# A change to a kernel

A Trainium2 kernel in raw Bass. Each change is traced through the code before it is run; then its result is given, and at the end why.

## The inputs

From the reference program:

~~~python
D_MODEL = 1024
BATCH = 1
SEQ = 512
DEPTH = 2
GRID_W = 64
CTX_LEN = 256
HEAD_DIM = 64
N_Q_HEADS = 8
N_KV_HEADS = 2
Q_GROUP = N_Q_HEADS // N_KV_HEADS
ATTN_W = N_Q_HEADS * HEAD_DIM
KV_W = N_KV_HEADS * HEAD_DIM
POOL_WINDOWS = (2, 4, 8, 16)
N_POOL_GROUPS = len(POOL_WINDOWS)
POOL_W = D_MODEL // 2
POOL_GROUP_W = POOL_W // N_POOL_GROUPS
CONV_W = D_MODEL // 2
CONV_K = 31
N_BRANCHES = 3
Q_END = ATTN_W
K_END = Q_END + KV_W
V_END = K_END + KV_W
P_END = V_END + POOL_W
C_END = P_END + 2 * CONV_W
IN_W = C_END + N_BRANCHES * D_MODEL
D_FF = -(-8 * D_MODEL // (3 * 256)) * 256
Q_BLOCK = 128
ROPE_THETA = 10000.0
EPS = 1e-6
kernel_name = 'hybrid_gqa_pool_conformer_prefix_dit'
_drawn_inputs = setup_inputs
def setup_inputs(seed: int = 0) -> dict:
    key = jax.random.key(seed)
    ks = jax.random.split(key, 32)
    f32 = jnp.float32
    D = D_MODEL
    def nrm(k, shape, scale):
        return jax.random.normal(k, shape, f32) * scale
    return {
        'x': nrm(ks[0], (BATCH, SEQ, D), 1.0),
        'c': nrm(ks[1], (BATCH, D), 1.0),
        'ctx': nrm(ks[2], (BATCH, CTX_LEN, D), 1.0),
        'c_ctx': nrm(ks[3], (D,), 1.0),
        'w_ada': nrm(ks[4], (DEPTH, D, 6 * D), 0.5 * D ** -0.5),
        'b_ada': nrm(ks[5], (DEPTH, 6 * D), 0.01),
        'g_pre1': 1.0 + nrm(ks[6], (DEPTH, D), 0.05),
        'g_post1': 1.0 + nrm(ks[7], (DEPTH, D), 0.05),
        'g_pre2': 1.0 + nrm(ks[8], (DEPTH, D), 0.05),
        'g_post2': 1.0 + nrm(ks[9], (DEPTH, D), 0.05),
        'w_in': nrm(ks[10], (DEPTH, D, IN_W), D ** -0.5),
        'q_norm': 1.0 + nrm(ks[11], (DEPTH, HEAD_DIM), 0.05),
        'k_norm': 1.0 + nrm(ks[12], (DEPTH, HEAD_DIM), 0.05),
        'w_attn_o': nrm(ks[13], (DEPTH, ATTN_W, D), ATTN_W ** -0.5),
        'pool_w': nrm(ks[14], (DEPTH, N_POOL_GROUPS, POOL_GROUP_W, POOL_GROUP_W), POOL_GROUP_W ** -0.5),
        'pool_scale': 1.0 + nrm(ks[15], (DEPTH, POOL_W), 0.05),
        'w_pool_o': nrm(ks[16], (DEPTH, POOL_W, D), POOL_W ** -0.5),
        'conv_dw': nrm(ks[17], (DEPTH, CONV_K, CONV_W), CONV_K ** -0.5),
        'conv_b': nrm(ks[18], (DEPTH, CONV_W), 0.01),
        'conv_ln_g': 1.0 + nrm(ks[19], (DEPTH, CONV_W), 0.05),
        'conv_ln_b': nrm(ks[20], (DEPTH, CONV_W), 0.01),
        'w_conv_o': nrm(ks[21], (DEPTH, CONV_W, D), CONV_W ** -0.5),
        'w_out': nrm(ks[22], (DEPTH, D, D), D ** -0.5),
        'w_ffn_in': nrm(ks[23], (DEPTH, D, 2 * D_FF), D ** -0.5),
        'w_ffn_out': nrm(ks[24], (DEPTH, D_FF, D), D_FF ** -0.5),
    }
def setup_inputs(seed=0):
    import zlib
    import numpy as np
    out = dict(_drawn_inputs(seed))
    spreads = {}
    factors = {'ctx': 4.27,
     'b_ada': 2.752,
     'g_post1': 2.727,
     'g_post2': 2.798,
     'q_norm': 8.0,
     'k_norm': 8.0,
     'pool_scale': 3.311,
     'conv_b': 8.0,
     'conv_ln_g': 4.166,
     'conv_ln_b': 28.013}
    for name, (base, spread) in spreads.items():
        noise = np.random.default_rng([zlib.crc32(name.encode()), seed]).standard_normal(out[name].shape)
        drawn = base * np.exp(spread * noise) if base else spread * noise
        out[name] = __import__('jax').numpy.asarray(drawn.astype(out[name].dtype))
    for name, factor in factors.items():
        out[name] = (out[name] * factor).astype(out[name].dtype)
    return out
~~~

## The kernel

This version passes the check below. Parts that the changes do not touch are left out, as marked.

~~~python
from contextlib import ExitStack
import numpy as np
import concourse.bass as bass
from concourse import mybir
F32 = mybir.dt.float32
F32R = mybir.dt.float32r
ACT = mybir.ActivationFunctionType
ALU = mybir.AluOpType
AX = mybir.AxisListType
P = 128
D = 1024
KT = D // P
CTX, LAT = 256, 512
T = CTX + LAT
LAYERS = 2
# ... lines 16 to 18 left out
EPS = 1e-6
# ... lines 20 to 29 left out
S_KV, S_Q, S_CONV, S_P0, S_POOL, S_P2, S_OUT, S_FF = 0, 4, 8, 16, 32, 56, 72, 80
# ... lines 31 to 36 left out
SLABS = _s
# ... lines 38 to 43 left out
K_ORDER = ((0, 1, 2, 3, 4, 5, 6, 7), (0, 4, 1, 5, 2, 6, 3, 7))
# ... lines 45 to 60 left out
TT = T // P
TOK = {"post1": 0, "post2": 0, "pre1": TT, "pre2": TT, "conv": 2 * TT, "k": 3 * TT, "q": 5 * TT,
# ... lines 63 to 80 left out
def build(nc, io, known):
    noted = {}
# ... lines 83 to 86 left out
        def up(self, *name):
            self.n += 1
            if name:
                assert name not in noted, name
                noted[name] = (self.name, self.n)
            return self.sem, 1
# ... lines 93 to 95 left out
    def seen(*name):
        if name not in known:
            assert not known, name
            return tallies["rounded"].sem, 1
        tally, value = known[name]
        return tallies[tally].sem, value
    ctx = ExitStack()
    with ctx:
# ... lines 104 to 147 left out
        gsq, xgy, gsq_sum, xgy_sum = y_tmp[:, 0:2], y_tmp[:, 2:4], y_tmp[:, 4], y_tmp[:, 5]
# ... lines 149 to 165 left out
        ps = ctx.enter_context(nc.psum_tensor("ps", [P, 8, 512], F32))
        psf = ps[:].rearrange("p b n -> p (b n)")
        A = [psf[:, 0:1024], psf[:, 1024:2048]]
        B = psf[:, 2048:3072]
        O = psf[:, 3072:3584]
        DD = psf[:, 3584:4096]
        OD, ODs = psf[:, 3072:4096], (O, DD)
        def token_sum(kind, c, n):
            c += (2048 if kind in ("post1", "post2", "conv") else 3584 if kind in ("gsq", "xgy") else
                  512 if kind == "pre1" else 3072)
            return psf[:, c:c + n]
# ... lines 177 to 191 left out
        pe_done = Tally("pe_done")
# ... lines 193 to 195 left out
        dve_tmp = Tally("dve_tmp")
        dve_lo = Tally("dve_lo")
        dve_out = Tally("dve_out")
        pool_norm = Tally("pool_norm")
# ... lines 200 to 254 left out
        def q_scale(unit):
            h, q0, nk, q, nq, b = unit
            c = TOK["q"] + (q0 // P + q) * HEADS + h
# ... lines 258 to 269 left out
            return ap.rearrange("p (k c) -> p k c", c=P)[:, :, HD * g:HD * (g + 1)]
        def by_key(ap):
            return ap.rearrange("p (k q) -> p k q", q=P)
        def low_half(b):
# ... lines 274 to 281 stand in the diff
            n = T - lo_of(ly)
            c = {"post1": 2048, "post2": 2048, "pre1": 3072, "pre2": 3072 if ly else 2048}[st]
            return psf[:, c:c + n]
        def product(ly):
# ... lines 286 to 289 left out
        def _(sp):
            total = LAYERS * SLABS
            def spread_inverse_sums(ly):
                lo = lo_of(ly)
                for j in range(BR):
                    sp.wait_ge(*seen("inverse", ly, j))
                    for h in (2 * j, 2 * j + 1):
                        sp.dma_start(io["inv"][ly, h, lo:T].rearrange("(t p) -> p t", p=P),
                                     unit_sum[:, h, lo // P:TT],
# ... lines 299 to 305 left out
            def load(s, blocks):
                if s == SLABS + RING + RAW:
                    for k in range(KT):
                        sp.wait_ge(*seen("x", 0, "post2", k))
                        sp.dma_start(io["xs"][:, k, :], x[:, k, :]).then_inc(x_stored, 16)
                if s % SLABS == S_CONV + 2 + RING:
                    spread_inverse_sums(s // SLABS)
                if s >= RAW:
                    sp.wait_ge(split, s - RAW + 1)
                sp.dma_start(raw[:, s % RAW, 0:blocks * P], io["w"][s][:, 0:blocks * P]).then_inc(
# ... lines 316 to 345 left out
            for k in range(KT):
                if k not in pool_last:
                    sp.wait_ge(*seen("x", 1, "post2", k))
                    sp.dma_start(io["out"][:, k, :], x[:, k, CTX:T]).then_inc(out_stored, 16)
        @block.gpsimd
        def _(pool):
# ... lines 352 to 357 left out
            def x_times(ly, st, lo, j):
# ... lines 359 to 362 left out
                if j >= 2:
                    pool.wait_ge(*seen("vadd", ly, st, j - 2))
# ... lines 365 to 367 left out
            def add_x(ly, st, lo, k):
# ... lines 369 to 372 left out
                nc.gpsimd.tensor_tensor(x[:, k, lo:T], x_old[:, k, lo:T], acc[:, k, lo:T], ALU.add).then_inc(
                    *pool_norm.up("x", ly, st, k))
            def ff_lows():
                pool.wait_ge(*seen("stat", 0, "pre2"))
                pool.wait_ge(*seen("fh", "shift"))
                nc.gpsimd.tensor_tensor(fl[:, :, 0:2], mod[:, 0, 3 * KT:4 * KT, :], fh[:, :, 0:2],
                                        ALU.subtract).then_inc(*pool_norm.up("fl", "shift"))
                for k in range(KT):
                    pool.wait_ge(*seen("fh", k))
                    pool.wait_ge(*seen("ft", k))
                    nc.gpsimd.tensor_tensor(fl[:, k, 2:2 + T], ns[:, k, :], fh[:, k, 2:2 + T],
                                            ALU.subtract).then_inc(*pool_norm.up("fl", k))
            def lows(ly, st, lo, tiles=range(KT)):
                for k in tiles:
                    pool.wait_ge(*seen("hh", ly, st, k))
                    pool.wait_ge(*seen("tb", ly, st, k))
                    nc.gpsimd.tensor_tensor(hl[:, k, lo:T], scaled_tile(k)[:, lo:T], hh[:, k, lo:T],
                                            ALU.subtract).then_inc(*pool_norm.up("hl", ly, st, k))
            split_run(0, 2)
            lows(0, "pre1", 0, range(2))
            split_run(2, RING)
            lows(0, "pre1", 0, range(2, 6))
            split_run(RING, RING + 1)
            lows(0, "pre1", 0, range(6, KT))
            at_s = RING + 1
            for ly in range(LAYERS):
                lo = lo_of(ly)
                split_run(at_s, ly * SLABS + S_CONV + 1 + RING)
                at_s = ly * SLABS + S_CONV + 1 + RING
                us = units(ly)
                for j in range(BR):
                    pool.wait_ge(*seen("free", "pv", ly, us[last_unit(us, j)][5]))
                    pool.wait_ge(inverse_loaded, 16 * (HEADS * ly + 2 * j + 2))
                    nc.gpsimd.tensor_tensor(o_raw[:, j, lo:T], o_raw[:, j, lo:T], inverse_rows(j)[:, lo:T],
                                            ALU.mult).then_inc(*pool_norm.up("o", ly, j))
                for j in range(KT):
                    stop = ly * SLABS + S_OUT + j + RING
                    split_run(at_s, stop)
                    at_s = stop
# ... lines 412 to 417 stand in the diff
                        add_x(1, "post1", lo, k)
                    lows(1, "pre2", lo, K_ORDER[1])
                if ly == 0:
                    for j in range(KT):
# ... lines 422 to 424 left out
                        if j < KT - 1:
                            x_times(ly, "post2", lo, j)
                    split_run(at_s, SLABS + RING)
                    at_s = SLABS + RING
                    for k in pool_adds:
                        add_x(0, "post2", 0, k)
                    lows(1, "pre1", 0, K_ORDER[1])
                    at_s = SLABS + S_Q + 1
                    pool.wait_ge(split, at_s)
                else:
                    split_run(at_s, LAYERS * SLABS)
                    for k in pool_last:
                        add_x(ly, "post2", lo, k)
        @block.tensor
        def _(pe):
# ... lines 440 to 444 left out
            def gemm(out, slabs, xh, xl, cols, k_ready=None, first=0, within={}):
                kt = 0
                n_k = sum(nb for _, nb in slabs)
                for s, nb in slabs:
                    pe.wait_ge(split, s + 1)
                    for b in range(nb):
                        if k_ready is not None:
                            pe.wait_ge(*k_ready(kt))
                        for n, (w, m) in enumerate(((wh, xh), (wh, xl), (wl, xh))):
                            for c0, c1, _ in cols:
                                ins = nc.tensor.matmul(
                                    at(out, c0, c1), w[:, s % RING, b * P:(b + 1) * P], m[:, kt, first + c0:first + c1],
                                    start=(kt == 0 and n == 0), stop=(kt == n_k - 1 and n == 2))
                        kt += 1
# ... lines 459 to 465 stand in the diff
                    steps += [("high", i)] + ([("low", i - 1)] if i else [])
                steps.append(("low", n_k - 1))
                for n_step, (kind, i) in enumerate(steps):
                    sa, sb, b, k = blocks[i]
# ... lines 470 to 477 stand in the diff
                        for n, (w, m) in enumerate(((wh, xh), (wl, xh)) if kind == "high" else ((wh, xl),)):
                            for ap, c0, c1, first_in_bank, last_in_bank in out:
                                ins = nc.tensor.matmul(ap, w[:, s % RING, b * P:(b + 1) * P],
                                                       m[:, k, first + c0:first + c1],
                                                       start=opens and n == 0 and first_in_bank,
                                                       stop=closes and last_in_bank)
                        if kind == "low" and (i == n_k - 1 or blocks[i + 1][0] != sa):
                            ins.then_inc(used, 1)
                    if after is not None:
                        after(kind, k)
            def keep_warm(s, n):
                pe.wait_ge(split, s + 1)
                for _ in range(n):
                    nc.tensor.matmul(psf[:, 512:1024], wh[:, s % RING, 0:P], wh[:, s % RING, 0:512], start=True, stop=True)
            def shift_late(kind, k):
                n = 2 if (kind, k) == ("high", 0) else k + 3 if kind == "low" else KT
# ... lines 494 to 498 left out
            def spread_c():
# ... lines 500 to 503 left out
                ins.then_inc(*pe_done.up("c_spread"))
# ... lines 505 to 513 left out
            def sums(mat, src, cols, need, *name, w="B"):
# ... lines 515 to 518 left out
                ins.then_inc(*pe_done.up(*name))
            def token_sums(src, lo, kind, start=True, stop=True):
                for t in range(lo // P, TT):
                    first, last = t == lo // P, t == TT - 1
                    ins = nc.tensor.matmul(token_sum(kind, TOK[kind] + t, 1), src[:, t * P:(t + 1) * P], ones[:, 0:1],
                                           start=start and first, stop=stop and last)
                return ins
            def head_sums(src, lo, col, per_tile):
                for t in range(lo // P, TT):
                    c = col + t * per_tile
                    ins = nc.tensor.matmul(token_sum("q", c, 2), src[:, t * P:(t + 1) * P],
                                           blk[:, 0:P:HD], start=True, stop=True)
                return ins
            def spread(lo, kind, *name, heads=1, w="B", to=None):
                take(w, "spread", *name)
                pe.wait_ge(*seen("rs", *name))
                rows = P // heads
                for t in range(lo // P, TT):
                    for h in range(heads):
                        c = TOK[kind] + t * heads + h
                        out = at(B if w == "B" else OD, t * P, (t + 1) * P) if to is None else to[:, t * P - lo:(t + 1) * P - lo]
# ... lines 540 to 542 left out
                ins.then_inc(*pe_done.up("spread", *name))
            def t_cols(t):
                return lambda c0, c1: t[:, c0:c1]
            def renorm(ly, st, lo, nxt, s, fill):
                pe.wait_ge(*seen("yadd", ly, st, KT - 2))
                if nxt:
                    pe.wait_ge(*seen("uadd", ly, st, KT - 2))
                token_sums(t3, lo, st, stop=False)
                take(0, "warm", ly, st)
                keep_warm(s, fill[0])
                pe.wait_ge(*seen("ysq", ly, st, KT - 1))
                token_sums(t2, lo, st, start=False).then_inc(*pe_done.up("stat", ly, st))
                noted[("free", "warm", ly, st)] = noted[("stat", ly, st)]
# ... lines 556 to 565 stand in the diff
            pe.wait_ge(const_loaded, 16 * 2)
            pe.wait_ge(*seen("silu"))
            spread_c()
            fill(5, LAT)
            pe.wait_ge(*seen("sq_sum", KT - 1))
            token_sums(scaled_tile(0), 0, "pre1").then_inc(*pe_done.up("stat", 0, "pre1"))
            fill(1, LAT)
            last_use["B"] = last_use["OD"] = ("c_spread",)
            spread(0, "pre1", 0, "pre1", w=1, to=at(A[1], 0, T))
# ... lines 575 to 580 left out
            pe.wait_ge(*seen("free", "spread", 0, "pre1"))
            fill(2, LAT)
            for ly in range(LAYERS):
                s0 = ly * SLABS
                lo = lo_of(ly)
                cols, full = chunks(lo), chunks(0)
                def high_ready(k):
                    return seen("hh", ly, "pre1", k)
                def low_ready(k):
                    return seen("hl", ly, "pre1", k)
# ... lines 591 to 593 left out
                def head_products(n):
# ... lines 595 to 602 left out
                    head_sums(square, c[0][0], col, per).then_inc(*pe_done.up("stat", ly, n))
# ... lines 604 to 615 left out
                ins.then_inc(*pe_done.up("vt", ly))
# ... lines 617 to 627 left out
                def scores(u):
# ... lines 629 to 634 left out
                    pieces = ([(0, 0, CTX, 0), (0, CTX, T, CTX)] if nk == T else
                              [(r, 0, CTX, r * CTX) for r in range(2)])
                    for r, c0, c1, to in pieces:
                        for part in range(2):
                            t0 = q0 + (q + r) * P
# ... lines 640 to 642 left out
                    ins.then_inc(*pe_done.up("scores", ly, u))
                take(1, "cval", ly, 0)
                gemm(A[1], [(s0 + S_CONV + 1, 8)], hh, hl, cols, within={5: lambda: scores(0), 7: lambda: scores(1)})
                def transposes(u):
# ... lines 647 to 650 left out
                    for half in range(2):
# ... lines 652 to 655 left out
                        ins.then_inc(*pe_done.up("pt", ly, u, half))
                    last_use["B"] = ("pt", ly, u, 1)
                def values(u, part, parts):
# ... lines 659 to 673 left out
                    if part == parts - 1:
                        ins.then_inc(*pe_done.up("pv", ly, b))
# ... lines 676 to 705 left out
                for kind, g in POOL_ORDER[:7]:
                    if kind == "u":
# ... lines 708 to 713 left out
                for j in range(KT):
                    if j == 2:
                        sums(ones, lambda c0, c1: cacc[:, 0, c0:c1], cols, ("cysum", ly), "cmu", ly)
                    if j == 4:
                        pe.wait_ge(*seen("cqsum", ly))
                        token_sums(cacc[:, 0, :], lo, "conv").then_inc(*pe_done.up("stat", ly, "conv"))
                    if j == 5:
                        spread(lo, "conv", ly, "conv")
# ... lines 722 to 725 left out
                         None if j else lambda k: seen("ypl", ly, k))
                for j in range(KT):
                    branch(2, ych, ycl, j, lambda k: seen("ycl", ly, k))
                for j in range(KT):
# ... lines 730 to 741 stand in the diff
                f0 = 0
                for g, nf in enumerate(GROUPS):
                    for f in range(f0, f0 + nf):
                        s = s0 + FF_IN[g] + 2 * (f - f0)
                        if f == 0:
                            take(0, "ffa", ly, f)
                            take(1, "ffb", ly, f)
                            if ly == 0:
                                pe.wait_ge(*seen("fh", "shift"))
                                pe.wait_ge(*seen("fl", "shift"))
                                gemm_pair(pair_pieces(ff_cols), [(s, s + 1, k, k) for k in K_ORDER[0]], ff_x,
                                          lambda k: seen("fh", k), lambda k: seen("fl", k), first, spread_late)
                            else:
                                gemm_pair(pair_pieces(ff_cols), [(s, s + 1, k, k) for k in K_ORDER[1]], ff_x,
                                          lambda k: seen("hh", ly, "pre2", k), lambda k: seen("hl", ly, "pre2", k))
                            continue
                        take(0, "ffa", ly, f)
                        gemm(A[0], [(s, 8)], *ff_x, ff_cols, first=first)
                        take(1, "ffb", ly, f)
                        gemm(A[1], [(s + 1, 8)], *ff_x, ff_cols, first=first)
                    s = s0 + FF_OUT[g]
                    for j in range(KT):
                        take(j % 2, "ffo", ly, g, j)
# ... lines 765 to 771 stand in the diff
        @block.scalar
        def _(act):
            nxt = [0]
            total = LAYERS * SLABS
            def rounds(s):
                while nxt[0] <= min(s, total - 1):
                    n = nxt[0]
                    nb = slab_blocks(n % SLABS)
# ... lines 780 to 784 left out
                    nxt[0] += 1
# ... lines 786 to 792 left out
            def first_high():
                act.wait_ge(*seen("spread", 0, "pre1"))
                nc.scalar.activation(t1[:, 0:T], at(A[1], 0, T), ACT.Copy).then_inc(
                    *act_out.up("free", "spread", 0, "pre1"))
# ... lines 797 to 807 left out
                for k in range(KT):
# ... lines 809 to 811 left out
                    modulated(hh[:, k], k, act_hi, "hh", 0, "pre1", k)
                    if k + 1 < KT:
                        shift(k + 1)
                    modulated(scaled_tile(k), k, act_tmp, "tb", 0, "pre1", k)
# ... lines 816 to 818 left out
                nc.scalar.activation(spare[:], ones[:, 0:1], function)
            def ff_high():
                nc.scalar.activation(fh[:, :, 0:2], mod[:, 0, 3 * KT:4 * KT, :], ACT.Copy).then_inc(
                    *act_hi.up("fh", "shift"))
# ... lines 823 to 834 stand in the diff
                act.wait_ge(x_spilled, 16)
                act.wait_ge(*seen("ft", KT - 1))
                nc.scalar.activation(x[:, KT - 1, :], factor(0, "pre2"), ACT.Copy).then_inc(*act_out.up("scale"))
                noted[("free", "spread", 0, "pre2")] = noted[("scale",)]
            def root(kind, n, *name, scale=1.0):
                act.wait_ge(*seen("var", *name))
                buf = token_rs[:, TOK[kind]:TOK[kind] + n]
                nc.scalar.activation(buf, buf, ACT.Sqrt, scale=scale).then_inc(*act_tmp.up("rs", *name))
            def h_high(ly, st, lo, shift):
                for k in K_ORDER[1]:
                    act.wait_ge(*seen("tb" if k in late else "t", ly, st, k))
                    t = scaled_tile(k)
                    if k in late:
                        nc.scalar.activation(hh[:, k, lo:T], t[:, lo:T], ACT.Copy).then_inc(*act_hi.up("hh", ly, st, k))
                        if k == late[0] and st == "pre1":
                            rounds(SLABS + S_Q)
# ... lines 851 to 862 left out
            def y_gain_squares(ly, st, lo, j):
                if j >= 2:
                    act.wait_ge(*seen("uadd", ly, st, j - 2))
                act.wait_ge(*seen("gy", ly, st, j))
                nc.scalar.activation(gsq[:, j % 2, lo:T] if j else at(B, lo, T), acc[:, j, lo:T],
                                     ACT.Square).then_inc(*act_out.up("gsq", ly, st, j))
# ... lines 869 to 885 left out
            for ly in range(LAYERS):
# ... lines 887 to 1086 left out
                for k in range(KT):
                    act.dma_start(xm[:, k, lo:T], (io["x"] if ly == 0 else io["xs"])[:, k, lo:T]).then_inc(
# ... lines 1089 to 1107 left out
                for g, nf in enumerate(GROUPS):
# ... lines 1109 to 1130 left out
                    if g == 2:
                        table_for(ACT.Sqrt)
                        if ly == 0:
                            act.wait_ge(*seen("free", "ffb", ly, FT - 1))
                            act.dma_start(x[:, KT - 1, :], io["xs"][:, KT - 1, :]).then_inc(x_back, 16)
                    for j in range(KT):
                        result_of(s0 + FF_OUT[g] + j)
                        if g == 0:
                            nc.scalar.activation(acc[:, j, lo:T], at(A[j % 2], lo, T), ACT.Copy).then_inc(
                                *act_out.up("free", "ffo", ly, g, j))
                        elif g == 2:
                            act.wait_ge(*seen("free", "ffo", ly, g, j))
                            y_squares(ly, "post2", lo, j, acc[:, j, lo:T], 1.0)
# ... lines 1144 to 1151 stand in the diff
                        act.dma_start(io["out"][:, k, :], x[:, k, CTX:T]).then_inc(out_stored, 16)
                    act.wait_ge(out_stored, 16 * KT)
        @block.vector
        def _(dve):
            v = nc.vector
            def link(ins, tally, *name):
                ins.then_inc(*tally.up(*name))
                dve.wait_ge(*tally.ago())
            def variance(kind, first, cols, n, *name):
                dve.wait_ge(*seen("stat", *name))
                c = TOK[kind] + first
                buf = token_rs[:, c:c + cols]
                link(v.tensor_scalar(buf, token_sum(kind, c, cols), 1.0 / n, EPS, ALU.mult, ALU.add), dve_tmp)
                link(v.reciprocal(buf, buf), dve_tmp, "var", *name)
            def y_add(ly, st, lo, j):
                dve.wait_ge(*seen("ysq", ly, st, j))
                if j:
                    v.tensor_tensor(t3[:, lo:T], t3[:, lo:T], (t1, t2)[j % 2][:, lo:T], ALU.add).then_inc(
                        *dve_tmp.up("yadd", ly, st, j))
                    dve.wait_ge(*dve_tmp.ago())
                else:
                    noted[("yadd", ly, st, 0)] = noted[("ysq", ly, st, 0)]
            def gain_adds(ly, st, lo, j):
                if j == 0:
# ... lines 1176 to 1186 stand in the diff
                out = xgy_sum[:, lo:T] if j >= KT - 2 else at(OD, lo, T)
                link(v.tensor_tensor(out, old, xgy[:, j % 2, lo:T], ALU.add), dve_tmp, "vadd", ly, st, j)
            def last_product(ly, st, lo):
                x_old = xm if st == "post1" else x
                if st == "post1":
                    dve.wait_ge(x_loaded[KT - 1], 16 * (ly + 2))
                else:
                    dve.wait_ge(x_back, 16)
                dve.wait_ge(*seen("gy", ly, st, KT - 1))
                v.tensor_tensor(xgy[:, 1, lo:T], x_old[:, KT - 1, lo:T], acc[:, KT - 1, lo:T], ALU.mult).then_inc(
                    *dve_tmp.up("xgy", ly, st, KT - 1))
            def post_scale(ly, st, lo, k):
                v.tensor_tensor(acc[:, k, lo:T], acc[:, k, lo:T], factor(ly, st), ALU.mult).then_inc(
                    *dve_tmp.up("rt", ly, st, k))
            def next_variance(ly, st, lo, nxt):
                t0 = lo // P
                n = TT - t0
                dve.wait_ge(*seen("stat", *nxt))
# ... lines 1205 to 1217 stand in the diff
                link(v.tensor_tensor(x[:, k, lo:T], xm[:, k, lo:T], product(ly), ALU.add), dve_tmp, "x", ly, "post1", k)
            def residual_in_parts(k):
                for c0, c1, out in product_pieces():
                    v.tensor_tensor(out, acc[:, k, c0:c1], factor(0, "post2")[:, c0:c1], ALU.mult).then_inc(*dve_tmp.up())
                for n, (c0, c1, out) in enumerate(product_pieces()):
                    dve.wait_ge(*dve_tmp.ago(1))
                    ins = v.tensor_tensor(x[:, k, c0:c1], x[:, k, c0:c1], out, ALU.add)
# ... lines 1225 to 1236 stand in the diff
                    dve.wait_ge(*seen("x", ly, st, k))
                    if k in late:
                        for c0, c1, piece in product_pieces() if lo == 0 else [(lo, T, product(ly))]:
                            s = int(c0 < CTX)
                            link(v.scalar_tensor_tensor(
                                out=piece, in0=x[:, k, c0:c1], scalar=gain[:, nxt[0], which, k, s:s + 1],
                                in1=factor(ly, nxt[1])[:, c0 - lo:c1 - lo], op0=ALU.mult, op1=ALU.mult), dve_tmp)
                            ins = v.tensor_scalar(scaled_tile(k)[:, c0:c1], piece, mod[:, nxt[0], shift + k, s:s + 1],
                                                  None, ALU.add)
                            link(ins, dve_tmp, *(("tb", *nxt, k) if c0 == 0 or lo else ()))
                        return
                    for c0, c1, s in chunks(lo):
                        ins = v.scalar_tensor_tensor(
                            out=scaled_tile(k)[:, c0:c1], in0=x[:, k, c0:c1],
                            scalar=gain[:, nxt[0], which, k, s:s + 1], in1=factor(ly, nxt[1])[:, c0 - lo:c1 - lo],
                            op0=ALU.mult, op1=ALU.mult)
                        ins.then_inc(*(dve_tmp.up("t", *nxt, k) if s == 0 else dve_tmp.up()))
                def residual(k):
                    if st == "post1":
                        residual_in_psum(ly, lo, k)
                    else:
                        residual_in_parts(k)
                variance(st, lo // P, (T - lo) // P, D, ly, st)
                gain_adds(ly, st, lo, KT - 1)
# ... lines 1261 to 1276 stand in the diff
                    dve.wait_ge(split, s)
                    dve.wait_ge(rounded.sem, s + 1)
                    v.tensor_tensor(wl[:, s % RING], raw[:, s % RAW], wh[:, s % RING], ALU.subtract).then_inc(split, 1)
            def last_residual(ly, st, lo):
                dve.wait_ge(*seen("spread", ly, st))
                for k in range(KT):
                    if k in pool_last:
                        post_scale(ly, st, lo, k)
                        continue
                    link(v.tensor_tensor(product(ly), acc[:, k, lo:T], factor(ly, st), ALU.mult), dve_tmp)
                    link(v.tensor_tensor(x[:, k, lo:T], x[:, k, lo:T], product(ly), ALU.add), dve_tmp, "x", ly, st, k)
            def modulation(ly, g):
                m = mod[:, ly, 8 * g:8 * g + 8, :]
                b = vec[:, ly, V_BADA + 8 * g:V_BADA + 8 * g + 8]
                for s in range(2):
                    v.tensor_tensor(m[:, :, s], m[:, :, s], b, ALU.add).then_inc(*dve_out.up())
# ... lines 1293 to 1296 left out
                for s in range(2):
                    gv = vec[:, ly, col:col + KT]
                    if g in (1, 4):
                        ins = v.scalar_tensor_tensor(out=gain[:, ly, which, :, s], in0=m[:, :, s], scalar=1.0,
                                                     in1=gv, op0=ALU.add, op1=ALU.mult)
# ... lines 1302 to 1306 left out
            def ada_dots(k, tile, scratch, rows):
                for s in range(2):
                    link(v.tensor_tensor_reduce(out=scratch, in0=tile, in1=rows(s), scale=1.0, scalar=0.0,
                                                op0=ALU.mult, op1=ALU.add,
# ... lines 1311 to 1329 left out
            v.tensor_scalar(scale_b[:], vec[:, 0, V_BADA + KT:V_BADA + 2 * KT], 1.0, None, ALU.add).then_inc(
                *dve_tmp.up())
            total = scaled_tile(0)
# ... lines 1333 to 1338 left out
            v.tensor_copy(x_sq[:, 0], token_sum("pre1", TOK["pre1"], TT)).then_inc(*dve_tmp.up("x_sq"))
            v.tensor_copy(c_row[:, 1, :], c_spread(1)).then_inc(*dve_tmp.up())
            def scale_tile(k):
# ... lines 1342 to 1345 left out
                v.tensor_scalar(gain[:, 0, 0, k, :], mod[:, 0, ADA_PE + k, :], scale_b[:, k:k + 1], vec[:, 0, g:g + 1],
                                ALU.add, ALU.mult).then_inc(*dve_out.up("gain", k))
            def by_token_factor(k):
                dve.wait_ge(*seen("free", "spread", 0, "pre1"))
# ... lines 1350 to 1355 left out
            for ly in range(LAYERS):
# ... lines 1357 to 1395 left out
                dve.wait_ge(*seen("spread", ly, "k"))
# ... lines 1397 to 1428 left out
                v.scalar_tensor_tensor(out=t3[:, lo:T], in0=t1[:, lo:T], scalar=1.0, in1=at(A[1], lo, T),
                                       op0=ALU.add, op1=ALU.mult).then_inc(*dve_out.up("free", "cval", ly, 0))
                plan = value_steps(us)
                for u in range(1, len(us) + 5):
# ... lines 1433 to 1445 left out
                    for done, part, parts in plan.get(u - 1, ()):
                        if part == parts - 1:
# ... lines 1448 to 1450 left out
                            v.tensor_tensor(o_raw[p:p + HD, h // 2, q0:q0 + 2 * P], ODs[b % 2][0:HD, 0:2 * P],
                                            low_half(b), ALU.add).then_inc(
# ... lines 1453 to 1488 left out
                def merge(b, j):
# ... lines 1490 to 1492 left out
                    if b == 0:
                        v.scalar_tensor_tensor(out=dst, in0=tt[:, lo:T], scalar=1.0, in1=at(A[1], lo, T),
                                               op0=ALU.add, op1=ALU.mult).then_inc(*dve_out.up(*name))
# ... lines 1496 to 1569 left out
                def ln_squares():
                    for j in range(BR):
                        dve.wait_ge(*seen("csq", ly, j))
                        ins = (v.tensor_copy(ca[0], ca[2]) if j == 0 else
                               v.tensor_tensor(ca[0], ca[0], ca[2 + j % 2], ALU.add))
                        link(ins, dve_tmp, "cqadd", ly, j)
                    noted[("cqsum", ly)] = noted[("cqadd", ly, BR - 1)]
                def ln_scale():
                    dve.wait_ge(*seen("spread", ly, "conv"))
                    for j in range(BR):
                        v.tensor_tensor(cy[j], cy[j], at(B, lo, T), ALU.mult).then_inc(*dve_tmp.up("cn", ly, j))
                    noted[("free", "spread", ly, "conv")] = noted[("cn", ly, BR - 1)]
                def ln_silu(j):
                    dve.wait_ge(*seen("cth", ly, j))
                    link(v.scalar_tensor_tensor(out=cy[j], in0=ca[2 + j % 2], scalar=1.0, in1=cy[j], op0=ALU.add,
# ... lines 1585 to 1603 left out
                    ada_step(ly, "p1", j)
                for j in range(KT):
                    merge(2, j)
                    ada_step(ly, "p2", j)
                for j in range(KT):
# ... lines 1609 to 1618 stand in the diff
                    dve.wait_ge(*seen("scale"))
                for g, nf in enumerate(GROUPS):
                    for f in range(f0, f0 + nf):
                        s = s0 + FF_IN[g] + 2 * (f - f0)
                        if ly:
                            dve.wait_ge(*seen("fth", ly, f))
                            link(v.scalar_tensor_tensor(out=t2[:, lo:T], in0=t1[:, lo:T], scalar=1.0,
                                                        in1=at(A[0], lo, T), op0=ALU.add, op1=ALU.mult),
# ... lines 1627 to 1630 left out
                            noted[("ffv", ly, f)] = noted[("free", "ffb", ly, f)]
                        else:
# ... lines 1633 to 1637 left out
                            v.scalar_tensor_tensor(out=t2[:, lo:T], in0=t1[:, lo:T], scalar=1.0, in1=t2[:, lo:T],
                                                   op0=ALU.add, op1=ALU.mult).then_inc(*dve_tmp.up())
# ... lines 1640 to 1644 left out
                            for c0, c1, st in chunks(lo):
                                ins = v.scalar_tensor_tensor(out=t3[:, c0:c1], in0=t3[:, c0:c1],
                                                             scalar=ff_bias[:, 1, st:st + 1], in1=t2[:, c0:c1],
                                                             op0=ALU.add, op1=ALU.mult)
# ... lines 1649 to 1656 left out
                    for j in range(KT):
                        if g:
                            dve.wait_ge(used, s0 + FF_OUT[g] + j + 1)
                            link(v.tensor_tensor(acc[:, j, lo:T], acc[:, j, lo:T], at(A[j % 2], lo, T), ALU.add),
                                 dve_out, "free", "ffo", ly, g, j)
                        if g < 2:
                            ada_step(ly, f"ffo{g}", j)
                            continue
                        if ly == 0 and 0 < j < KT - 1:
                            gain_adds(ly, "post2", lo, j - 1)
# ... lines 1667 to 1674 stand in the diff
                    variance("post2", lo // P, (T - lo) // P, D, ly, "post2")
                    last_residual(ly, "post2", lo)
    return noted
def program(nc, scratch, io):
    known = build(scratch[0], scratch[1], {})
    build(nc, io, known)
def slabs_of(l, w_in, w_attn_o, pool_w, w_pool_o, w_conv_o, w_out, w_ffn_in, w_ffn_out, out):
# ... lines 1682 to 1689 left out
    for n, c in ((S_KV, q_end), (S_KV + 1, q_end + KV * HD)):
        put_tiles(n, w_in, c, K_ORDER[l][0:4])
        put_tiles(n + 2, w_in, c, K_ORDER[l][4:8])
# ... lines 1693 to 1699 left out
    for j in range(KT):
        put(S_P0 + 2 * j, w_in, g_end + j * P)
        put(S_P0 + 2 * j + 1, w_attn_o, j * P, 0, BR)
        put(S_STEP["gate", j], w_in, g_end + D + j * P)
        put(S_STEP["value", j], w_pool_o, j * P, 0, BR)
        put(S_P2 + 2 * j, w_in, g_end + 2 * D + j * P)
# ... lines 1706 to 1742 left out
def kernel(**inputs):
# ... lines 1744 to 1772 left out
    def core():
        nc = Bacc("TRN2", target_bir_lowering=False, num_devices=1, dynamic_dma_scratch_size=1024)
        io = {k: nc.dram_tensor(f"in_{k}", v.shape, F32, kind="ExternalInput").ap() for k, v in arrays.items()}
        io["xs"] = nc.dram_tensor("x_between", (P, KT, T), F32).ap()
        io["inv"] = nc.dram_tensor("inverse_sums", (LAYERS, HEADS, T), F32).ap()
        io["out"] = nc.dram_tensor("out", (P, KT, LAT), F32, kind="ExternalOutput").ap()
# ... lines 1779 to 1784 left out
~~~

## The check

Each version is built for the chip and then run in the instruction-level simulator with its race detector on. The run must end, and the outputs must be finite and agree with the reference within bounds. A version can fail by a data race, a semaphore race, a deadlock, NaN or inf, wrong values, a read of memory that it has not written, or a refusal by the build. The simulator fills memory that was never written with NaN and refuses most reads of bytes that still belong to an earlier tile.

## Change 1, to the kernel above

~~~diff
--- before.py
+++ after.py
@@ -274,8 +274,8 @@
             return t1[0:HD, 2 * P * (b % 2):2 * P * (b % 2 + 1)]
         def inverse_rows(j):
             return ada_raw[:, j % 2]
-        pool_last, pool_adds = (0, 1, 2, 4, 6), (4, 5, 6, 7)
-        late = K_ORDER[1][5:]
+        pool_last, pool_adds = (0, 1, 2, 4, 6), (4, 5, 6)
+        late = K_ORDER[1][6:]
         def scaled_tile(n):
             return ns[:, n]
         def factor(ly, st):
@@ -412,6 +412,11 @@
                     if j < KT - 1:
                         x_times(ly, "post1", lo, j)
                 if ly == 0:
+                    pool.wait_ge(*seen("xgy", 0, "post1", KT - 1))
+                    pool.wait_ge(*seen("uadd", 0, "post1", KT - 1))
+                    pool.wait_ge(*seen("vadd", 0, "post1", KT - 2))
+                    nc.gpsimd.tensor_tensor(xgy_sum, xgy_sum, xgy[:, 1], ALU.add).then_inc(
+                        *pool_norm.up("vadd", 0, "post1", KT - 1))
                     ff_lows()
                 else:
                     for k in pool_adds:
@@ -459,7 +464,7 @@
                         if kt in within:
                             within[kt]()
                     ins.then_inc(used, 1)
-            def gemm_pair(pieces, blocks, xs, high_ready, low_ready, first=0, between=None, after=None):
+            def gemm_pair(pieces, blocks, xs, high_ready, low_ready, first=0, after=None):
                 (xh, xl), n_k = xs, len(blocks)
                 steps = []
                 for i in range(n_k):
@@ -470,8 +475,6 @@
                     if kind == "high":
                         if i == 0 or blocks[i - 1][0] != sa:
                             pe.wait_ge(split, sb + 1)
-                        if between is not None:
-                            between(k)
                     pe.wait_ge(*(high_ready if kind == "high" else low_ready)(k))
                     opens, closes = n_step == 0, n_step == len(steps) - 1
                     for out, s in zip(pieces, (sa, sb)):
@@ -556,10 +559,12 @@
                 keep_warm(s, fill[1])
                 spread(lo, st, ly, st, to=factor(ly, st))
                 if nxt:
+                    keep_warm(s, 1)
+                    pe.wait_ge(*seen("uadd", ly, st, KT - 1))
+                    token_sums(gsq_sum, lo, "gsq", stop=False)
+                    keep_warm(s, 1)
                     pe.wait_ge(*seen("vadd", ly, st, KT - 1))
-                    token_sums(xgy_sum, lo, "xgy", stop=False)
-                    pe.wait_ge(*seen("uadd", ly, st, KT - 1))
-                    token_sums(gsq_sum, lo, "gsq", start=False).then_inc(*pe_done.up("stat", *nxt))
+                    token_sums(xgy_sum, lo, "xgy", start=False).then_inc(*pe_done.up("stat", *nxt))
                     keep_warm(s, fill[2])
             pe.wait_ge(*seen("blank"))
             fill(3, LAT)
@@ -730,12 +735,12 @@
                     take(j % 2, "out", ly, j)
                     gemm(A[j % 2], [(s0 + S_OUT + j, 8)], mh, ml, cols,
                          k_ready=(lambda k: seen("ml", ly, k)) if j == 0 else None)
-                renorm(ly, "post1", lo, (ly, "pre2"), s0 + S_FF, (3, 3, 8 if ly == 0 else 6))
+                renorm(ly, "post1", lo, (ly, "pre2"), s0 + S_FF, (1, 3, 1 if ly == 0 else 6))
                 if ly:
                     spread(lo, "pre2", ly, "pre2", w="OD", to=factor(ly, "pre2"))
                     keep_warm(s0 + S_FF, 6)
-                def spread_late(k):
-                    if k == KT - 1:
+                def spread_late(kind, k):
+                    if (kind, k) == ("high", KT - 1):
                         pe.wait_ge(*seen("x", 0, "post1", KT - 1))
                         spread(0, "pre2", 0, "pre2", to=factor(0, "pre2"))
                 ff_x, ff_cols, first = ((hh, hl), cols, 0) if ly else ((fh, fl), [(-2, CTX, 1), (CTX, T, 0)], 2)
@@ -765,7 +770,7 @@
                         gemm(A[j % 2], [(s + j, nf)], midh, midl, cols,
                              k_ready=(lambda k: seen("midl", ly, f0 + k)) if j == 0 else None)
                     f0 += nf
-                renorm(ly, "post2", lo, (1, "pre1") if ly == 0 else None, SLABS, (3, 3, 6))
+                renorm(ly, "post2", lo, (1, "pre1") if ly == 0 else None, SLABS, (3, 4, 6))
                 if ly == 0:
                     spread(0, "pre1", 1, "pre1", w="OD", to=factor(0, "pre1"))
                     keep_warm(SLABS, 8)
@@ -823,12 +828,12 @@
                 for k in range(KT):
                     act.wait_ge(*seen("x", 0, "post1", k))
                     for out, at0, tally, name in ((fh, 2, act_hi, "fh"), (ns, 0, act_tmp, "ft")):
+                        if k == KT - 1 and name == "ft":
+                            root("pre2", TT, 0, "pre2")
                         for c0, c1, s in chunks(0):
                             ins = nc.scalar.activation(out[:, k, at0 + c0:at0 + c1], x[:, k, c0:c1], ACT.Copy,
                                                        scale=gain[:, 0, 2, k, s:s + 1])
                         ins.then_inc(*tally.up(name, k))
-                    if k == 3:
-                        root("pre2", TT, 0, "pre2")
                 act.dma_start(io["xs"][:, KT - 1, :], x[:, KT - 1, :]).then_inc(x_spilled, 16)
                 table_for(ACT.Tanh)
                 act.wait_ge(*seen("spread", 0, "pre2"))
@@ -1144,8 +1149,8 @@
                             y_gained(ly, "post2", lo, j, acc[:, j, lo:T], 3)
                             if ly == 0:
                                 y_gain_squares(ly, "post2", lo, j)
+                root("post2", TT, ly, "post2")
                 rounds(s0 + SLABS + RING - 1)
-                root("post2", TT, ly, "post2")
                 if ly:
                     for k in pool_last:
                         act.wait_ge(*seen("x", ly, "post2", k))
@@ -1176,11 +1181,15 @@
                     noted[("uadd", ly, st, 0)] = noted[("gsq", ly, st, 0)]
                     noted[("vadd", ly, st, 0)] = noted[("xgy", ly, st, 0)]
                     return
+                square_add(ly, st, lo, j)
+                product_add(ly, st, lo, j)
+            def square_add(ly, st, lo, j):
                 dve.wait_ge(*seen("gsq", ly, st, j))
                 dve.wait_ge(*seen("gsq", ly, st, 0))
                 out = gsq_sum[:, lo:T] if j >= KT - 2 else at(B, lo, T)
                 old = gsq_sum[:, lo:T] if j == KT - 1 else at(B, lo, T)
                 link(v.tensor_tensor(out, old, gsq[:, j % 2, lo:T], ALU.add), dve_tmp, "uadd", ly, st, j)
+            def product_add(ly, st, lo, j):
                 dve.wait_ge(*seen("xgy", ly, st, j))
                 dve.wait_ge(*seen("xgy", ly, st, 0))
                 old = xgy_sum[:, lo:T] if j == 1 or j == KT - 1 else at(OD, lo, T)
@@ -1205,13 +1214,15 @@
                 r = token_rs[:, TOK[st] + t0:TOK[st] + TT]
                 old, new = x_sq[:, 0, t0:TT], x_sq[:, 1, t0:TT]
                 link(v.tensor_tensor(new, token_sum("gsq", TOK["gsq"] + t0, n), r, ALU.mult), dve_tmp)
-                link(v.scalar_tensor_tensor(out=new, in0=token_sum("xgy", TOK["xgy"] + t0, n), scalar=2.0, in1=new,
+                change, total = DD[:, 64:64 + n], DD[:, 96:96 + n]
+                link(v.scalar_tensor_tensor(out=change, in0=token_sum("xgy", TOK["xgy"] + t0, n), scalar=2.0, in1=new,
                                             op0=ALU.mult, op1=ALU.add), dve_tmp)
-                link(v.tensor_tensor(new, new, r, ALU.mult), dve_tmp)
-                link(v.tensor_tensor(old, old, new, ALU.add), dve_tmp)
+                link(v.tensor_tensor(change, change, r, ALU.mult), dve_tmp)
+                link(v.tensor_tensor(total, old, change, ALU.add), dve_tmp)
                 buf = token_rs[:, TOK[nxt[1]] + t0:TOK[nxt[1]] + TT]
-                link(v.tensor_scalar(buf, old, 1.0 / D, EPS, ALU.mult, ALU.add), dve_tmp)
+                link(v.tensor_scalar(buf, total, 1.0 / D, EPS, ALU.mult, ALU.add), dve_tmp)
                 link(v.reciprocal(buf, buf), dve_tmp, "var", *nxt)
+                v.tensor_copy(old, total).then_inc(*dve_tmp.up())
             def residual_in_psum(ly, lo, k):
                 dve.wait_ge(x_loaded[k], 16 * (ly + 2))
                 link(v.tensor_tensor(product(ly), acc[:, k, lo:T], factor(ly, "post1"), ALU.mult), dve_tmp)
@@ -1225,12 +1236,12 @@
                     ins.then_inc(*dve_tmp.up(*(("x", 0, "post2", k) if n else ())))
             def renorm_ff():
                 variance("post1", 0, TT, D, 0, "post1")
-                gain_adds(0, "post1", 0, KT - 1)
+                last_product(0, "post1", 0)
+                square_add(0, "post1", 0, KT - 1)
                 dve.wait_ge(*seen("spread", 0, "post1"))
                 for k in range(KT):
                     residual_in_psum(0, 0, k)
-                    if k == 2:
-                        next_variance(0, "post1", 0, (0, "pre2"))
+                next_variance(0, "post1", 0, (0, "pre2"))
                 noted[("free", "spread", 0, "post1")] = noted[("x", 0, "post1", KT - 1)]
             def renorm(ly, st, lo, nxt, which, shift):
                 def scaled(k):
@@ -1261,16 +1272,17 @@
                 dve.wait_ge(*seen("spread", ly, st))
                 dve.wait_ge(*seen("gy", ly, st, KT - 1))
                 residual(0)
+                next_variance(ly, st, lo, nxt)
                 post_scale(ly, st, lo, 4)
-                next_variance(ly, st, lo, nxt)
-                for k in pool_adds[1:]:
-                    post_scale(ly, st, lo, k)
+                post_scale(ly, st, lo, 5)
                 dve.wait_ge(*seen("spread", *nxt))
                 for k in K_ORDER[1]:
-                    if k in (1, 2, 3):
+                    if k in (1, 2, 3, 7):
                         residual(k)
                     scaled(k)
-                noted[("free", "spread", ly, st)] = noted[("x", ly, st, 3)]
+                    if k == 0:
+                        post_scale(ly, st, lo, 6)
+                noted[("free", "spread", ly, st)] = noted[("x", ly, st, 7)]
                 noted[("free", "spread", *nxt)] = noted[("tb", *nxt, late[-1])]
                 if nxt[1] == "pre1":
                     s = SLABS + S_Q
@@ -1609,10 +1621,10 @@
                     if j:
                         y_add(ly, "post1", lo, j - 1)
                         gain_adds(ly, "post1", lo, j - 1)
-                last_product(ly, "post1", lo)
                 if ly == 0:
                     renorm_ff()
                 else:
+                    last_product(ly, "post1", lo)
                     renorm(ly, "post1", lo, (ly, "pre2"), 2, 3 * KT)
                 f0 = 0
                 if ly == 0:
@@ -1667,8 +1679,9 @@
                         if j < KT - 1:
                             y_add(ly, "post2", lo, j)
                         if ly == 0 and j == KT - 2:
-                            gain_adds(ly, "post2", lo, j)
+                            square_add(ly, "post2", lo, j)
                 if ly == 0:
+                    product_add(ly, "post2", lo, KT - 2)
                     last_product(ly, "post2", lo)
                     renorm(ly, "post2", lo, (1, "pre1"), 0, 0)
                 else:
~~~

### Trace

1. The hunks, in the order of the diff.
   - Constants: `pool_adds` becomes (4, 5, 6) and `late` becomes (3, 7).
   - Pool: in layer 0 it adds `xgy[:, 1]` into `xgy_sum`, before `ff_lows`.
   - `gemm_pair`: `between` goes; `after` moves into its position.
   - PE `renorm`: gsq token sums come first and open the bank, xgy sums second; an extra `keep_warm`.
   - PE post1 and post2 calls: fill counts, and `spread_late(kind, k)`.
   - ACT `ff_high`: `root("pre2")` moves to before ft 7.
   - ACT tail: `root("post2")` goes before `rounds`.
   - DVE: `gain_adds` splits into `square_add` and `product_add`.
   - `next_variance`: uses PSUM scratch `DD[:, 64:..]` and `DD[:, 96:..]`; a copy to `old` follows "var".
   - `renorm_ff`: the variance comes after all residuals.
   - DVE `renorm`: tile 7 becomes a DVE residual; the order of scales changes.
   - Callers: `last_product` and `product_add` move.

2. Tiles of x. K_ORDER[1] is (0,4,1,5,2,6,3,7). DVE does residuals 0, then 1, 2, 3, 7; Pool adds 4, 5, 6 after post_scale 4, 5, and 6 (issued after scaled(0)). Is any of the eight missing or named twice? No: in `renorm`, ("x", .., 7) now comes from `residual_in_psum` or `residual_in_parts` alone. Scaled(4) waits for Pool's x 4, whose scale was already issued. Tile 6 leaves `late`, and both `scaled` and `h_high` branch on that same tuple. `noted[("tb", *nxt, late[-1])]` is still tile 7. Closed.

3. Scratch for late tiles. Residual 7 writes the `product_pieces`, adds them into x, then scaled(7) waits for x 7, whose dve_tmp count is the second add's. Scaled(3) ended with a linked read of the piece before residual 7 rewrote it. Closed.

4. Pool's new add. Operands are SBUF slices of `y_tmp`, legal for GpSimd. It waits for "xgy" 7 (`last_product`), "uadd" 7 and "vadd" 6. DVE no longer notes ("vadd", 0, "post1", 7), because `renorm_ff` calls only `square_add`; Pool notes it once. PE waits for it before reading `xgy_sum`, then signals "stat"; `ff_lows` waits for that "stat". Later writes of `xgy` by Pool therefore follow its own add's completion. Whether `fh` or `ns` shares bytes with `y_tmp` stands in left-out lines. Nothing printed shows a fault.

5. Accumulation bits. Both sums lie in bank 7 (3584 on). The Trainium skill's PSUM page says a starting matmul clears the bits of the whole bank over the quadrants written, and later matmuls overwrite where bits are clear. The first gsq matmul now starts; all xgy matmuls use start=False on other columns. The `keep_warm` between them writes 512:1024, bank 1. Does gsq overwrite OD columns still in use by the vadd accumulation? `product_add` 6 moves OD to `xgy_sum` and is linked before `square_add` 7, and PE waits for "uadd" 7. Closed, in layer 0 post2 also: `product_add(KT - 2)`, `last_product`, variance, then `square_add` 7.

6. Layer-0 FFN pair. The steps end high 7, low 6, low 7. After high 7, `spread_late` waits for x 7 and "rs". ACT issues fh 7, then root (needs "var", from DVE after residual 7), then ft 7; low 7 alone needs fl 7 and so ft 7. No cycle. The spread writes B, and all post1 factor reads precede x 7. The call passes `spread_late` in the seventh position, now `after`. Closed.

7. `root("post2")` before `rounds`. "var" needs "stat", and PE's `keep_warm(SLABS, 3)` before that stat needs split SLABS+1, thus slab SLABS rounded. Could ACT be withholding it? `result_of` is left out, but it is called for each FF_OUT slab, and the remaining `rounds(s0 + SLABS + RING - 1)` is exactly RING past the last slab; earlier calls would reach slab SLABS if they look ahead similarly. No cycle is shown.

8. Operands of `next_variance`. Each DVE instruction has at most one tensor input in PSUM: token sum with r; token sum with `new` in SBUF; change with r; `old` in SBUF with change; total alone. All are fp32. Legal. `change` is at 3648 and `total` at 3680, up to 6 columns each. TOK of gsq and xgy is left out.

9. Lifetime of `total`. The order is `link(v.reciprocal(buf, buf), dve_tmp, "var", *nxt)` and only then `v.tensor_copy(old, total)`. "var" releases ACT's Sqrt, which signals "rs", which releases PE's spread. What does the spread write?
   - Layer 0 post1 to pre2: factor at 2048:2816, no touch of bank 7.
   - Layer 1 post1 to pre2: factor starts at 3072 and covers T - lo columns. With lo = CTX this is 3072:3584, bank 6 only.
   - Layer 0 post2 to layer 1 pre1: `spread(0, "pre1", 1, "pre1", w="OD", to=factor(0, "pre1"))`, factor at 3072:3840. Tile t = 4 writes 3584:3712, which contains 3680:3686, the very columns of `total`.

10. Is that copy ordered before the spread? The copy is issued after the reciprocal completes and increments dve_tmp with an unnamed `up()`. ACT's root waits only for "var", one count earlier. PE waits for "rs", preceded by `take("OD", ...)`. The body of `take` is left out; the printed names it could wait for are frees of earlier OD users, and the free noted for this spread, "tb" of tile 7, comes after the spread. In `renorm` PE's last wait is "vadd" 7, before `next_variance`. So no printed wait makes the copy precede the PE write. In the old code every DVE read of that bank preceded "var", so the chain var, rs, spread covered them.

11. Could timing hide it? The copy is six columns and ACT's Sqrt lies between, so the value is likely right in practice. That is timing, not an order. The PSUM page also has the bank as the unit of conflict: PE's write and a VectorE read of one bank and quadrant need a semaphore. The other scratch writes are before "var" and so are ordered.

12. Weighing. The pair of DVE copy reading 3680:3686 and PE spread writing 3584:3712 in layer 0 post2 has no order in the printed lines. It holds on every schedule as a missing edge, though values would probably agree. Everything else traced closes, with left-out aliasing of `fh` and `ns` and left-out `result_of` as lesser risks. The forecast is a data race on PSUM bank 7.

Verdict before the run: it fails with a data race (chance of passing: 33 in 100).

### Result

The version failed with a data race.

~~~text
PsumBankConflict: PSUM bank conflict (core 0): PE WRITE(ps) and the earlier DVE READ(ps) both use PSUM bank 7, partitions 0-31, and nothing orders them: the earlier instruction is DVE instruction #1172 and engine PE is only synchronized with DVE instructions through #1171.
Prior Instruction I-18900 : DVE TensorCopy wait:S[dve_tmp]>=342 out=[dt.float32@x_sq_set:[[12, 128], [1, 6]]] in=[dt.float32@ps_set+3680:[[4096, 128], [1, 6]]]  update:S[dve_tmp]++1
Current Instruction I-9465 :  PE Matmult out=[dt.float32@ps_set+3584:[[4096, 128], [1, 128]]] in=[dt.float32@const_set:[[2112, 128], [1, 128]], dt.float32@token_rs_set+10:[[78, 128], [0, 128]]] start_tensor_calc=True stop_tensor_calc=True tile_size=(128, 128) tile_position=(0, 0) 
~~~

## Trying a fix

Steps 9 and 10 found this fault. DVE instruction #1172 is the `tensor_copy` from 3680; its wait on `dve_tmp` for 342 is the reciprocal's link, and PE's knowledge ends at #1171. The matmul at 3584 is the spread's tile 4. The copy must precede "var", once for all callers.

~~~diff
--- before.py
+++ after.py
@@ -1222,6 +1222,6 @@
                 buf = token_rs[:, TOK[nxt[1]] + t0:TOK[nxt[1]] + TT]
                 link(v.tensor_scalar(buf, total, 1.0 / D, EPS, ALU.mult, ALU.add), dve_tmp)
+                v.tensor_copy(old, total).then_inc(*dve_tmp.up())
                 link(v.reciprocal(buf, buf), dve_tmp, "var", *nxt)
-                v.tensor_copy(old, total).then_inc(*dve_tmp.up())
             def residual_in_psum(ly, lo, k):
                 dve.wait_ge(x_loaded[k], 16 * (ly + 2))
~~~

The "var" count now includes the copy's increment, so the chain var, rs, spread orders the last DVE read of bank 7 before the PE write. The link after `total` still orders the write of `old`, and the number of increments stays the same. The copy and the reciprocal touch different bytes. What remains is a second fault behind this one, in the moved tile 7 work or in left-out aliasing; the printed lines show none. Chance of passing: 74 in 100.

The patched version passed the check.

The run confirms that the edge in bank 7 was the failing fault and that no second one hid behind it; the patched version was not run on a chip. The patch cures the fault and gives up only the place of the copy outside the chain to "var". "The copy must precede "var"" is too strong: a named increment of the copy, waited for by PE before `spread(0, "pre1", 1, "pre1", w="OD", to=factor(0, "pre1"))`, would also order it.

## Why change 1 failed

The deciding rule is that a count releases only what it includes: an increment issued behind the one named "var" is not part of it, and an engine that follows from "var" knows nothing of the read. Before the change no read of the token sums' bank in `next_variance` stood behind "var", so the existing chain covered all of them.

On a chip the edge is missing too. The PSUM page says a TensorE write and a VectorE read on one bank and quadrant at once raise `PSUM_COLLISION`, and colliding reads return wrong data. The short copy would usually finish before ACT's Sqrt and PE's spread; whether they would overlap is not run.

The trace in hindsight. The forecast was right, and steps 9 and 10 decided it; both hold on the fault. Two details are wrong, and neither bears on the forecast. Step 1 counts one extra `keep_warm` in PE's `renorm`, but the diff adds two `keep_warm(s, 1)` lines. Step 10 calls "vadd" 7 PE's last wait there, but `keep_warm(s, fill[2])` follows and waits on `split` again, for a count that `keep_warm(s, fill[0])` had already waited for. Step 10 rested on the left-out body of `take`; the message settles that it adds no order here. Step 4 (bytes of `fh` and `ns`), step 7 (`result_of`) and the TOK columns of step 8 rested on left-out lines; the patched version, which keeps those lines, passed, so none fails the check.

To carry over. When a change moves scratch into a PSUM bank that a later matmul writes, check that the matmul waits, itself or through other engines, for a count that includes the completion of the last read of the scratch.
